# Two-layer transformer with fox, latent and memory attention and gated FFN

A Trainium2 kernel in Tile, and a series of changes to it. Each change is traced through the code, then its result is given.

The kernel runs two layers over 1024 tokens, each with attention heads, an output projection and a feed-forward part with convolution and gating. TensorE multiplies operands split into a high and a low F32R half, and ScalarE, VectorE and GpSimd split operands; ScalarE and VectorE evacuate PSUM, and VectorE and GpSimd form sums. The up projection of `FFN` computes each of 22 column chunks with seven block products into accumulators `a`, `b`, `c` and `d`, while `look` prepares operands for later products. PSUM is divided into two two-bank S tiles, one O tile and three X tiles, and `psB` hands out O on every fourth call and X otherwise. Tile dependencies order producers and consumers, and while `pin[0]` is set, `late` keeps matmuls and transposes in program order.

## The inputs

The reference program's inputs, by name, type and shape:

~~~text
x: float32 [1, 1024, 1024]
mem: float32 [1, 256, 1024]
positions: int32 [1, 1024]
norm_mix: float32 [2, 1024]
norm_ffn: float32 [2, 1024]
w_out: float32 [2, 1024, 1024]
mem_norm: float32 [1024]
w_mem_kv: float32 [1024, 512]
mem_q_gain: float32 [2, 64]
mem_k_gain: float32 [2, 64]
fox_w_in: float32 [1, 1024, 2572]
fox_b_f: float32 [1, 12]
fox_q_gain: float32 [1, 64]
fox_k_gain: float32 [1, 64]
mla_w_in: float32 [1, 1024, 672]
mla_qa_norm: float32 [1, 256]
mla_kva_norm: float32 [1, 128]
mla_w_q_up: float32 [1, 256, 1152]
mla_w_kv_up: float32 [1, 128, 1536]
mla_q_gain: float32 [1, 96]
mla_k_gain: float32 [1, 96]
moba_w_in: float32 [0, 1024, 2560]
moba_q_gain: float32 [0, 64]
moba_k_gain: float32 [0, 64]
ffn_w_up: float32 [2, 1024, 5632]
ffn_conv_w: float32 [2, 3, 5632]
ffn_conv_b: float32 [2, 5632]
ffn_w_down: float32 [2, 2816, 1024]
~~~

## The kernel

This version passes the check below. Parts that the changes do not touch are left out, as marked.

~~~python
from contextlib import ExitStack, nullcontext
import concourse.bass as bass
import concourse.tile as tile
from concourse import mybir
from concourse._compat import with_exitstack
F32 = mybir.dt.float32
F32R = mybir.dt.float32r
BF16 = mybir.dt.bfloat16
I32 = mybir.dt.int32
AF = mybir.ActivationFunctionType
OP = mybir.AluOpType
AX = mybir.AxisListType.X
PSUM = bass.MemoryType.PSUM
DRAM = bass.MemoryType.DRAM
P = 128
D = 1024
S = 1024
NT = S // P
ND = D // P
MEM = 256
NH = 12
NMH = 4
HD = 64
MIX = NH * HD
FOX_IN = 3 * MIX + NH + NMH * HD
MLA_IN = 256 + 128 + 32 + NMH * HD
QK = 96
DFF = 2816
NCH = DFF // P
EPS = 1e-6
NEG = -1e30
INV_FREQ = [float(10000.0 ** (-(2 * i) / 32)) for i in range(16)]
# ... lines 33 to 35 left out
MAGIC = 12582912.0
CAUSAL_GROUPS = [
# ... lines 38 to 44 left out
FULL_GROUPS = [
# ... lines 46 to 48 left out
CAUSAL_MAX = [
# ... lines 50 to 60 left out
FULL_MAX = [([(2 * i, 0, 256, 0, 0, 0), (2 * i + 1, 0, 256, 256, 0, 0)], 2, 2 * i) for i in range(4)]
@with_exitstack
def hybrid_kernel(ctx: ExitStack, tc: tile.TileContext, A, out):
# ... lines 64 to 67 left out
    def copy(eng, o, i):
        if eng == "a":
            nc.scalar.copy(o, i)
        elif eng == "v":
            nc.vector.tensor_copy(o, i)
        else:
            nc.gpsimd.tensor_copy(o, i)
    def sub(eng, o, a, b):
        (nc.vector if eng == "v" else nc.gpsimd).tensor_tensor(o, a, b, op=OP.subtract)
    def mul(eng, o, a, b):
        (nc.vector if eng == "v" else nc.gpsimd).tensor_tensor(o, a, b, op=OP.mult)
    def split(hi, lo, src, he="a", le="p"):
        copy(he, hi, src)
        sub(le, lo, src, hi.bitcast(F32))
    pin = [False]
    def matmul(*a, **k):
        r = nc.tensor.matmul(*a, **k)
        return late(r) if pin[0] else r
    def transpose(*a, **k):
        r = nc.tensor.transpose(*a, **k)
        return late(r) if pin[0] else r
    def mm(o, l, r, start, stop=False):
        matmul(o, l, r, start=start, stop=stop, skip_group_check=True)
    def mm3(o, terms):
        n = len(terms)
        for i, (l, r) in enumerate(terms):
            matmul(o, l, r, start=(i == 0), stop=(i == n - 1))
    psum = ctx.enter_context(tc.tile_pool(name="psum", bufs=2, space=PSUM))
    def psS():
        return psum.tile([P, 1024], F32, name="psS", tag="S", bufs=2)
    def psO():
        return psum.tile([P, 512], F32, name="psO", tag="O", bufs=1)
    def psX():
        return psum.tile([P, 512], F32, name="psX", tag="X", bufs=3)
    ps_turn = [0]
    def psB():
        ps_turn[0] = (ps_turn[0] + 1) % 4
        return psX() if ps_turn[0] else psO()
    def open_pool(name, bufs, **kw):
        return tc.alloc_tile_pool(name=name, bufs=bufs, reuse_waits="tile", **kw)
    const = open_pool("const", 1)
    small = open_pool("small", 2)
    dram = tc.alloc_tile_pool(name="dram", bufs=1, space=DRAM)
    x1_d = dram.tile([S, D], F32, name="x1")
    xr_d = dram.tile([S, D], F32, name="xr")
    g_d = dram.tile([DFF, S], F32, name="g")
    X = {}
    def late(ins):
        return tc.keep_in_program_order(ins)
    def row_bcast(t, src, n):
        late(nc.sync.dma_start(t, bass.AP(tensor=src.tensor, offset=src.offset, ap=[[0, P], [1, n]])))
    ident = const.tile([P, P], F32, name="ident")
# ... lines 120 to 122 left out
    zero1 = const.tile([P, 1], F32, name="zero1")
    nc.vector.memset(zero1, 0.0)
    warm = const.tile([P, 1], F32, name="warm")
    nc.scalar.activation(warm, zero1, AF.Square)
    ones1 = const.tile([P, 64], F32, name="ones1")
    nc.vector.memset(ones1, 1.0)
    idb = const.tile([P, P], BF16, name="idb")
    mS = const.tile([P, P], BF16, name="mS")
    mQ = const.tile([P, 256], BF16, name="mQ")
    sel4 = const.tile([4, P], F32R, name="sel4")
    VHm = const.tile([P, 2, NMH, 65], F32R, name="VHm")
    VLm = const.tile([P, 2, NMH, 64], F32R, name="VLm")
    kmem = const.tile([P, 2, MEM], F32, name="kmem")
    b_f = const.tile([P, NH], F32, name="b_f")
    g_cols = const.tile([P, 16], F32, name="g_cols")
# ... lines 138 to 152 left out
    GAINS = [("fox_q", A["fox_q_gain"][0], HD, HD ** -0.5), ("fox_k", A["fox_k_gain"][0], HD, None),
# ... lines 154 to 158 left out
    GC = {g[0]: i for i, g in enumerate(GAINS)}
    def gains():
        rows = small.tile([16, P], F32, name="g_rows", bufs=1)
        nc.vector.memset(rows, 0.0)
        for i, (key, src, n, scale) in enumerate(GAINS):
            late(nc.sync.dma_start(rows[i:i + 1, 0:n], bass.AP(tensor=src.tensor, offset=src.offset, ap=[[0, 1], [1, n]])))
        px = psX()
        transpose(px[:, 0:16], rows, ident[:16, :16])
        nc.vector.tensor_copy(g_cols, px[:, 0:16])
# ... lines 168 to 170 left out
    def gc(key, n):
        i = GC[key]
        return g_cols[0:n, i:i + 1]
    def rsqrt(ss, n, width):
        v = small.tile([P, 32], F32, name="rs_v")[:, :width]
        y = small.tile([P, 32], F32, name="rs_y", bufs=6)[:, :width]
        t = small.tile([P, 32], F32, name="rs_t")[:, :width]
# ... lines 178 to 184 left out
    def sumsq(acc, src, n):
        junk = small.tile([P, 1024], BF16, name="junk", bufs=1)
        nc.scalar.activation(junk[:, :n], src, AF.Square, accum_out=acc)
    class Norm:
        def __init__(self, src, gain):
            self.src, self.gain, self.r, self.h = src, gain, {}, {}
        def stats(self, *ts):
            ss = small.tile([P, 4], F32, name="n_ss", bufs=3)
# ... lines 193 to 197 left out
        def scale(self, t, h):
            nc.vector.scalar_tensor_tensor(h, self.src(t), self.r[t], self.gain, op0=OP.mult, op1=OP.mult)
            self.h[t] = h
# ... lines 201 to 206 left out
    AHEAD = {0: (2, 3), 2: (4, 5), 4: (6, 7)}
# ... lines 208 to 211 left out
    def slot(name="slot", dt=F32):
        return pl.slots.tile([P, 1024], dt, name=name, tag="slot")
    LATER = (8, 20, 22)
    EARLY = 6
    GEND = 0.1
    VE = "vp"
    VD = 3
    G1 = 1.5
    EARLY_W = 1
    EV = ("v", "a")
    TURN = (3, 4)
    SPAN = {"final2": 0.68, "final2m": 0.75, "max2m": (0.0, 0.75), "max2": (0.0, 0.68), "prep2": (0.25, 1.0), "prep1": (0.0, 0.2), "max1": (0.25, 0.7), "max1m": (0.25, 0.8), "final1": 0.8}
    def attention(heads, leads, offset=0, bg=None, fill={}):
        def maxpass(h):
            mA = small.tile([P, 12], F32, name="mA")
            def chunk(segs, n, col):
                px = psX()
                width = segs[0][2]
                for qt, k0, nk, off, mc, mw in segs:
                    mm(px[:, off:off + nk], h.max_q(qt), h.max_k(k0, nk), True, True)
                    if mw:
                        mm(px[:, off + mc:off + mc + mw], idb, mQ[:, :mw], False, True)
                nc.vector.tensor_reduce(mA[:, col:col + n],
                                        px[:, :n * width].rearrange("p (a b) -> p a b", a=n), axis=AX, op=OP.max)
            def final():
                if len(h.max_chunks) > 4:
                    nc.vector.tensor_tensor(mA[:, 4:8], mA[:, 4:8], mA[:, 8:12], op=OP.max)
                px = psX()
                transpose(px[:8, :P], mA[:, 0:8], ident)
                row = small.tile([8, P], F32R, name="mrow")
# ... lines 242 to 244 left out
        def score_units(h, g):
            half, parts = h.groups[g]
            state = {}
            def part(i):
# ... lines 249 to 255 left out
                if h.causal and q0 == kt * P:
                    mm(ps[:, off:off + P], idb, mS, False, True)
                if i == len(parts) - 1:
                    pend.append((h, g, *probs(ps, off + n)))
            return [lambda i=i: part(i) for i in range(len(parts))]
        def probs(ps, w):
            pf = pl.pf.tile([P, 1024], F32, name="pf")[:, :w]
            ph = pl.p.tile([P, 1024], F32R, name="ph")[:, :w]
            plo = pl.p.tile([P, 1024], F32R, name="plo", bufs=pl.nplo)[:, :w]
# ... lines 265 to 273 left out
        def av_units(h, g, ph, plo):
            half, parts = h.groups[g]
            def hi(i):
                if i == 0 and (g == 0 or h.groups[g - 1][0] != half):
                    h.o[half] = psO()
                kt, q0, n, off = parts[i]
                c0 = q0 - half * 512
                vh, vl = h.v(kt)
                o = h.o[half]
                mm(o[:65, c0:c0 + n], vh, ph[:, off:off + n], i == 0 and (g == 0 or h.groups[g - 1][0] != half))
                mm(o[:64, c0:c0 + n], vl, ph[:, off:off + n], False)
            def lo(i):
                kt, q0, n, off = parts[i]
                c0 = q0 - half * 512
                vh, vl = h.v(kt)
                mm(h.o[half][:65, c0:c0 + n], vh, plo[:, off:off + n], False, True)
                if i == len(parts) - 1 and (g == len(h.groups) - 1 or h.groups[g + 1][0] != half):
                    evacuate(h, half)
            r = range(len(parts))
            return [lambda i=i: hi(i) for i in r], [lambda: [lo(i) for i in r]]
        def evacuate(h, half):
            if half == 0:
                h.oh = slot("oh")
                if h.row % 2 == 0:
                    pl.OT[h.row // 2] = h.oh
                    pl.sum[h.row // 2] = small.tile([16, P], F32, name="sums")
            copy("a" if h.causal else pl.ev, h.oh[:65, half * 512:half * 512 + 512], h.o[half][:65])
            if half == 1:
                r, b = divmod(h.row, 2)
                nc.sync.dma_start(pl.sum[r][8 * b:8 * b + 8, :], h.oh[64:65, :])
                if b:
                    nc.sync.dma_start(pl.OT[r][64:128, :], h.oh[0:64, :])
                    later.append([LATER[0], lambda: norm1(r)])
                    later.append([LATER[1], lambda: norm2(r, 0)])
                    later.append([LATER[2], lambda: norm2(r, 1)])
        def norm1(r):
            rec = small.tile([16, P], F32, name="rec", bufs=1)
            rhl = small.tile([16, 2, P], F32R, name="rhl", bufs=1)
# ... lines 312 to 317 left out
        def norm2(r, half):
            raw = pl.OT[r]
            hs = slice(half * 512, half * 512 + 512)
            px = psX()
            mm(px, sel4, pl.rows[r][:, hs], True, True)
            mul("v", raw[:, hs], raw[:, hs], px)
# ... lines 324 to 326 left out
        n = len(heads)
        later, pend, los = [], [], []
        with tc.high_priority(offset=offset):
            pieces = heads[0].prep() + maxpass(heads[0]) + (heads[1].prep() if leads[1] == 2 else [])
# ... lines 331 to 335 left out
        def tick():
            for a in list(later):
                a[0] -= 1
                if a[0] <= 0:
                    later.remove(a)
                    a[1]()
        pl.mark = []
# ... lines 343 to 345 left out
            def add(pieces, a, b):
                side.extend((a + (b - a) * j / len(pieces), f) for j, f in enumerate(pieces))
# ... lines 348 to 387 left out
        for lo in los:
            for u in lo:
                u()
        while len(later) > 3:
            tick()
        pin[0] = False
        return [a[1] for a in sorted(later, key=lambda a: a[0])]
    class Head:
        rows_eng = "vv"
# ... lines 397 to 408 left out
    def load_T(src, Th, Tl, tl0, tl1, gcol, n, half):
        px = psX()
        for i in range(4):
            transpose(px[:n, i * P:(i + 1) * P], src(half * 4 + i), ident)
# ... lines 413 to 416 left out
    def dup(dst, src):
        nc.sync.dma_start(dst.bitcast(F32), src.bitcast(F32))
    class FoxHead(Head):
# ... lines 420 to 422 left out
        def __init__(self, h, qk, v, cum):
            self.row, self.p, self.pv, self.cum = h, qk, v, cum
        def prep(self):
# ... lines 426 to 428 left out
            QA, KA, QB, KB = self.QA, self.KA, self.QB, self.KB
            def qt(half):
                load_T(lambda t: q[:, t * P + o:t * P + o + HD], QA, QB, 0, 64, gc("fox_q", HD), HD, half)
                if half:
                    dup(QB[64:128, :], QA[0:64, :])
# ... lines 434 to 445 left out
        def v(self, kt):
            return self.vh[:, kt], self.vl[:, kt]
        def max_q(self, qt):
            return self.QA[0:66, qt * P:(qt + 1) * P]
        def max_k(self, k0, nk):
            return self.KA[0:66, k0:k0 + nk]
        def passes(self, kt, q0, n):
            ks, qs = slice(kt * P, kt * P + P), slice(q0, q0 + n)
            return [(self.KB[:, ks], self.QB[:, qs]), (self.KA[0:67, ks], self.QA[0:67, qs])]
    class MemHead(Head):
        causal = False
        mrow = 64
        groups = FULL_GROUPS
        max_chunks = FULL_MAX
        def __init__(self, h, L, mq):
            self.h, self.row, self.L, self.mq = h, NH + h, L, mq
        def prep(self):
            h = self.h
            q = self.mq[h // 2]
            if self.L:
                T = pl.qk[h // 2]
# ... lines 467 to 470 left out
            QA, KA, QB, KB = self.QA, self.KA, self.QB, self.KB
            def qt(half):
                load_T(lambda t: q[:, t, o:o + HD], QA, QB, 0, 64, gc(f"mem_q{self.L}", HD), HD, half)
                if half:
                    dup(QB[64:128, :], QA[0:64, :])
            def kt():
                g = gc(f"mem_k{self.L}", HD)
                px = psX()
                for t in range(2):
                    transpose(px[:64, t * P:(t + 1) * P], kmem[:, t, h * HD:(h + 1) * HD], ident)
# ... lines 481 to 486 left out
        def v(self, kt):
            return VHm[:, kt, self.h], VLm[:, kt, self.h]
        def max_q(self, qt):
            return self.QA[0:64, qt * P:(qt + 1) * P]
        def max_k(self, k0, nk):
            return self.KA[0:64, k0:k0 + nk]
        def passes(self, kt, q0, n):
            ks, qs = slice(kt * P, kt * P + P), slice(q0, q0 + n)
            return [(self.KB[:, ks], self.QB[:, qs]), (self.KA[0:65, ks], self.QA[0:65, qs])]
    class MlaHead(Head):
        mrow = 96
        const_rows = ((1, 96, 97),)
        def __init__(self, h):
            self.row = h
        def prep(self):
            self.qk_tiles()
            i = self.row % 2
            QA, KA, QB, KB = self.QA, self.KA, self.QB, self.KB
            grp = pl.grp[self.row // 2]
            def kt(half):
                load_T(lambda t: grp.k[:, t, i, :], KA, KB, 0, QK, gc("mla_k", QK), QK, half)
            def qt(half):
                load_T(lambda t: grp.q[:, t, i, :], QA, QB, 0, QK, gc("mla_q", QK), QK, half)
            return [lambda: kt(0), lambda: qt(0), lambda: kt(1), lambda: qt(1)]
        def v(self, kt):
            grp, i = pl.grp[self.row // 2], self.row % 2
            return grp.vh[:, kt, i], grp.vl[:, kt, i]
        def max_q(self, qt):
            return self.QA[0:96, qt * P:(qt + 1) * P]
        def max_k(self, k0, nk):
            return self.KA[0:96, k0:k0 + nk]
        def passes(self, kt, q0, n):
            ks, qs = slice(kt * P, kt * P + P), slice(q0, q0 + n)
            return [(self.KB[0:96, ks], self.QA[0:96, qs]), (self.KA[0:96, ks], self.QB[0:96, qs]),
                    (self.KA[0:97, ks], self.QA[0:97, qs])]
    def qk_tiles(pool, order, n=None):
        pl.qk, pl.nqk, pl.rows_set = [None] * (n or len(order)), 0, set()
        for i in order:
            qk_set(pool, i)
    def qk_set(pool, i):
        pl.qk[i] = [pool.tile([P, S], F32R, name=f"{nm}{i}") for nm in ("QA", "KA", "QB", "KB")]
    def out_proj(L, load_x, after, rest, raws, new_w):
        for half in range(2):
            hs = slice(half * 512, half * 512 + 512)
            W = {}
            with tc.high_priority(offset=0 if half else tc.cur_priority - pl.mark[-EARLY_W]):
                for i, r in enumerate(pl.order):
                    raw = raws.tile([P, 512], F32, name="wo_raw")
                    nc.sync.dma_start(raw, A["w_out"][L, r * P:(r + 1) * P, hs])
                    w = new_w(half, i).tile([P, 2, 512], F32R, name="wo_w")
# ... lines 537 to 540 left out
            def terms(rs, t):
                ts = slice(t * P, (t + 1) * P)
                return [u for r in rs for u in ((pl.OTs[r][0][:, ts], W[r][:, 0]), (pl.OTs[r][0][:, ts], W[r][:, 1]),
                                                (pl.OTs[r][1][:, ts], W[r][:, 0]))]
            def add(t, pb):
                nc.vector.tensor_tensor(X[t][:, hs], X[t][:, hs], pb, op=OP.add)
                if half == 1:
                    after(t)
            order = pl.order
            t0 = 0
            if half == 0:
# ... lines 552 to 561 left out
                for t in range(4):
                    for i, (l, r) in enumerate(terms(order[-1:], t)):
                        mm(pbs[t], l, r, False, i == 2)
                    add(t, pbs[t])
                t0 = 4
            for t in range(t0, NT):
                pb = psB()
                mm3(pb, terms(order, t))
                add(t, pb)
    class FFN:
        PRODUCTS = {1: ("A11", "B11", "a"), 6: ("S2", "T2", "b"), 2: ("A12", "B21", "a"), 7: ("S3", "T3", "b"),
                    5: ("S1", "T1", "c"), 4: ("A22", "T4", "d"), 3: ("S4", "B22", "c")}
        FIRST = (1, 2, 6, 7, 4, 5, 3)
        ORDER = (1, 4, 6, 5, 7, 2, 3)
        LOOK = 5
        def __init__(self, L, side):
            self.L, self.side, self.other = L, side, "left" if side == "right" else "right"
            self.rp, self.fc = open_pool("f_raw", 3, side=side), open_pool("f_const", 1, side=side)
            self.cw = self.fc.tile([P, 4, 2 * NCH], F32, name="cw")
            self.raws, self.ops, self.sums, self.GW = {}, {}, {}, {}
            for c, j in ((0, 1), (0, 0), (1, 1)):
                self.load_up(c, j)
            self.x47, self.t1, self.t2, self.x03, self.hx = (open_pool(n, 1, side=side)
                                                             for n in ("x47", "f_T1", "f_T2", "x03", "f_gain"))
            for t in range(NT):
                X[t] = (self.x03 if t < 4 else self.x47).tile([P, D], F32, name=f"x{t}")
            self.T1, self.T2 = (p.tile([P, 4, 512], F32, name="f_T") for p in (self.t1, self.t2))
            self.gain = self.hx.tile([P, D], F32, name="f_gain")
            row_bcast(self.gain, A["norm_ffn"][L], D)
            self.norm = Norm(lambda t: X[t], self.gain)
        def ready(self, t):
# ... lines 593 to 595 left out
            if t >= 4:
                u = t - 4
                b12, b22 = X[t][:, 0:512], X[t][:, 512:1024]
                sub("v", self.T1[:, u], b12, X[u][:, 0:512])
                sub("v", self.T2[:, u], b22, self.T1[:, u])
                sub("p", b12, b22, b12)
        def load_up(self, c, j):
            raw = self.rp.tile([P, ND, P], F32, name="f_raw")
            col = j * DFF + c * P
            nc.sync.dma_start(raw, A["ffn_w_up"][self.L][:, col:col + P].rearrange("(c p) j -> p c j", p=P))
            self.raws[c, j] = raw
        def blocks(self, c):
            A1, A2 = (self.raws[c, j] for j in range(2))
            return {"A11": A1[:, 0:4], "A12": A1[:, 4:8], "A21": A2[:, 0:4], "A22": A2[:, 4:8]}
        def make_sums(self, c, *names):
            b = self.blocks(c)
            s = self.sums.setdefault(c, {})
            for n in names:
                s[n] = self.sp.tile([P, 4, P], F32, name=f"f_{n}")
# ... lines 615 to 623 left out
        def make_op(self, c, k, le="p"):
            n = self.PRODUCTS[k][0]
            src = self.sums[c][n] if n[0] == "S" else self.blocks(c)[n]
            op = self.op.tile([P, 2, 4, P], F32R, name="f_op")
            split(op[:, 0], op[:, 1], src, "a", le)
            self.ops[c, k] = op
        def taps(self):
            L = self.L
            raw = self.cr.tile([P, S], F32, name="f_cv")[0:2 * NCH, 0:512].rearrange("p (a b) -> p a b", a=4)
            nc.scalar.dma_start(raw[:, 0:3, :], A["ffn_conv_w"][L].rearrange("k (c j) -> c k j", j=P))
            nc.scalar.dma_start(raw[:, 3, :], A["ffn_conv_b"][L].rearrange("(c j) -> c j", j=P))
            px = psB()
            for k in range(4):
                transpose(px[:, k * 44:(k + 1) * 44], raw[:, k, :], ident[:44, :44])
            copy("v", self.cw, px[:, :176].rearrange("p (a b) -> p a b", a=4))
        def block(self, name):
            src = {"B11": lambda t: X[t][:, 0:512], "B21": lambda t: X[t][:, 512:1024],
                   "T3": lambda t: X[t + 4][:, 0:512], "B22": lambda t: X[t + 4][:, 512:1024],
                   "T1": lambda t: self.T1[:, t], "T2": lambda t: self.T2[:, t], "T4": lambda t: self.T2[:, t]}[name]
            pool = open_pool("f_" + name, 1, side=self.other)
            self.pools.append(pool)
            B = self.B[name] = pool.tile([P, 2, 4, 512], F32R, name="f_" + name)
            for t in range(4):
                px = psB()
                for d in range(4):
                    transpose(px[:, d * P:(d + 1) * P], src(t)[:, d * P:(d + 1) * P], ident)
                px = px.rearrange("p (d i) -> p d i", d=4)
                hi, lo = (B[:, i, :, t * P:(t + 1) * P] for i in range(2))
                copy("a", hi, px)
                sub("v", lo, px, hi.bitcast(F32))
        def bank(self, acc):
            if acc not in self.acc:
                if acc in "ac":
                    self.acc[acc] = psB()
                else:
                    ab = psS()
                    self.acc.update(b=ab[:, 0:512], d=ab[:, 512:1024])
            return self.acc[acc]
        def product(self, c, k):
            n, b, acc = self.PRODUCTS[k]
            op, B, o = self.ops.pop((c, k)), self.B[b], self.bank(acc)
            fresh = acc not in self.begun
            self.begun.add(acc)
            for d in range(4):
                for i, (x, y) in enumerate(((0, 0), (0, 1), (1, 0))):
                    mm(o, op[:, x, d], B[:, y, d], fresh and d == 0 and i == 0, d == 3 and i == 2)
        def behind(self, c, k):
            acc = self.acc
            tail, head = slice(512, 1024), slice(0, 512)
            def add(o, x, y):
                nc.vector.tensor_tensor(o, x, y, op=OP.add)
            if k == 1:
                self.p1 = self.pu.tile([P, 512], F32, name="f_p1")
                copy("a", self.p1, acc["a"])
            elif k == 6:
                self.u2 = self.pu.tile([P, 512], F32, name="f_u2", bufs=1)
                add(self.u2, acc["b"], self.p1)
            elif k == 2:
                self.cg = self.cr.tile([P, S], F32, name="f_cg")
                copy("a", self.cg[:, head], acc["a"])
            elif k == 7:
                self.u3 = self.pu.tile([P, 512], F32, name="f_u3", bufs=1)
                add(self.u3, acc["b"], self.p1)
                self.cv = self.cr.tile([P, S], F32, name="f_cv")
            elif k == 3:
                add(self.cg[:, tail], acc["c"], self.u2)
            self.done.add(k)
            for need, o, x in (({7, 5}, tail, "c"), ({7, 4}, head, "d")):
                if k in need and self.done >= need:
                    add(self.cv[:, o], acc[x], self.u3)
            if k in (4, 5, 7) and self.done >= {4, 5, 7}:
                self.val = self.conv(c, 1, self.cv)
            if k == 3:
                gate = self.conv(c, 0, self.cg)
                mul("v", self.val, gate, self.val)
                self.g[c] = self.val
                self.acc, self.begun, self.done = {}, set(), set()
        def conv(self, c, j, src):
            ch, cw = j * NCH + c, self.cw
            v = self.cvp.tile([P, S], F32, name="f_v")
# ... lines 704 to 710 left out
        def store(self, c):
            nc.sync.dma_start(g_d[c * P:(c + 1) * P, :], self.g.pop(c))
        def look(self, n):
            if n >= len(self.seq):
                return
            c, k = self.seq[n]
            i = n - 7 * c
            if i == (0 if c else 2):
                self.make_sums(c, "S1", "S2")
            self.make_op(c, k)
            if i == 2:
                self.make_sums(c, "S3", "S4")
            if i == (3 if c else 4) and c + 1 < NCH:
                self.load_up(c + 1, 0)
            if i == 5 and c + 2 < NCH:
                self.load_up(c + 2, 1)
        def run(self, finish):
            self.hx.release()
            self.op, self.sp, self.pu, self.cr = (open_pool(n, b, side=self.other) for n, b in
                                                  (("f_op", 6), ("f_S", 1), ("f_pu", 2), ("f_cr", 1)))
            self.B, self.g, self.pools = {}, {}, []
            self.acc, self.begun, self.done = {}, set(), set()
            self.seq = [(c, k) for c in range(NCH) for k in (self.ORDER if c else self.FIRST)]
            self.plan_down()
            pin[0] = True
            self.look(0)
            self.block("B11")
            self.taps()
            self.look(1)
            self.block("B21")
            self.look(2)
            def negated_T4():
                for u in range(4):
                    sub("pv"[u % 2], self.T2[:, u], X[u][:, 512:1024], self.T2[:, u])
                self.x03.release()
            def last_block():
                self.block("B22")
                self.x47.release()
                self.rp2, self.cvp = (open_pool(n, b, side=self.side) for n, b in (("f_raw4", 1), ("f_v", 3)))
            first = [(lambda: self.block("T2"), lambda: self.look(3)),
                     (negated_T4, lambda: self.block("T3"), lambda: self.look(4)),
                     (lambda: self.block("T4"), self.t2.release, lambda: self.look(5), lambda: self.look(6)),
                     (lambda: self.block("T1"), self.t1.release, lambda: self.look(7)),
                     (last_block, lambda: self.look(8)),
                     (lambda: self.look(9), lambda: self.look(10)),
                     (lambda: self.look(11),)]
            for n, (c, k) in enumerate(self.seq):
                self.product(c, k)
                if n == len(self.seq) - 1:
                    break
                self.behind(c, k)
                for f in first[n] if n < 7 else (lambda: self.look(n + self.LOOK),):
                    f()
                if c and n - 7 * c == 2:
                    self.store(c - 1)
                if n == len(self.seq) - 6:
# ... lines 767 to 771 left out
                if n == len(self.seq) - 3:
                    self.dlook(1)
            for p in self.pools[::-1]:
                p.release()
            self.even, self.odd, self.op2 = (open_pool(n, b, side=self.other) for n, b in
                                             (("f_even", 1), ("f_odd", 1), ("f_op2", 4)))
            self.slots = [[pool.tile([P, S], F32, name=f"f_d{i}") for i in range(8)] for pool in (self.even, self.odd)]
# ... lines 779 to 781 left out
            for t in range(NT) if self.side == "right" else range(NT - 1, -1, -1):
                X[t] = xp.tile([P, D], F32, name=f"f_x{t}")
# ... lines 784 to 796 left out
            self.slots[0] += [self.cr.tile([P, S], F32, name=n) for n in ("f_cv", "f_cg")]
            for n, (s, k, i) in enumerate(self.dseq):
# ... lines 799 to 801 left out
                if n:
                    with urgent() if n < 4 else nullcontext():
                        self.dlook(n + 2)
            pin[0] = False
            for p in (self.op2, self.odd, self.even, self.cr, self.pu, self.sp, self.op):
                p.release()
            self.xp = xp
        def close(self):
            for p in (self.xp, self.cvp, self.rp2, self.fc, self.rp):
                p.release()
        DOWN = {1: ("A11", "B11", 0, True, (0, 0)), 5: ("S1", "T1", 1, True, (1, 1)), 6: ("S2", "T2", 0, False, (0, 1)),
                3: ("S4", "B22", 1, False, (0, 1)), 7: ("S3", "T3", 0, False, (1, 1)), 2: ("A12", "B21", 1, True, (0, 0)),
                4: ("A22", "T4", 0, False, (1, 0))}
        BLOCKS = (4, 4, 3)
        TURN = (((None, None, None, None, 0, 1, 2, 3), (4, 5, 6, 7, 8, 9, 0, 1), (4, 5, 6, 7, 8, 9)),
                (range(8), range(8), range(2, 8)))
        DS = ((("S1", "p1a"), ("S2", "p1b"), ("S3", "u3"), ("S4", "u2")),) * 2 + ((("S1", "p1a"), ("S2", "u3"), ("S3", "S4")),)
        def plan_down(self):
            self.blocks_of, c = [], 0
            for n in self.BLOCKS:
                self.blocks_of.append([c + 2 * i for i in range(n)])
                c += 2 * n
            self.dseq = [(s, k, i) for s, cs in enumerate(self.blocks_of) for k in self.DOWN for i in range(len(cs))]
            self.dops, self.dT, self.D, self.dtiles = {}, {}, {}, {}
        def sum_tile(self, n):
            if n not in self.dtiles:
                self.dtiles[n] = (self.sp.tile([P, 4, P], F32, name="f_" + n).rearrange("p a b -> p (a b)") if n[0] == "S"
                                  else self.pu.tile([P, 512], F32, name="f_" + n[:2], bufs=2 if n[0] == "p" else 1))
            return self.dtiles[n]
        def load_down(self, s, i, odd):
# ... lines 832 to 834 left out
            for j, src in enumerate((g_d, A["ffn_w_down"][self.L])):
                if c == 0 or c == 2:
                    pool = self.rp2 if c and j else self.rp
                    raw = pool.tile([P, ND, P], F32, name="f_raw").rearrange("p a b -> p (a b)")
# ... lines 839 to 843 left out
        def operand(self, s, i, name, j):
            h0, h1 = slice(0, 512), slice(512, 1024)
            e, o = (self.D.get((s, i, odd, j)) for odd in range(2))
            if name in ("A11", "B11"):
                return e[:, h0]
            if name in ("A21", "B12", "S3", "T3"):
                return e[:, h1]
            if name in ("A12", "B21"):
                return o[:, h0]
            if name in ("A22", "B22"):
                return o[:, h1]
            return self.dT[s, i, j]
        def down_sums(self, s, k, i):
            g, w = ({n: self.operand(s, i, n, j) for n in names} if k != 1 else None
                    for j, names in enumerate((("A11", "A12", "A21", "A22"), ("B11", "B12", "B21", "B22"))))
            if k == 5:
                for j in range(2):
                    self.dT[s, i, j] = self.sum_tile(self.DS[s][i][j])
            S_, T_ = (self.dT.get((s, i, j)) for j in range(2))
            if k == 5:
                nc.vector.tensor_tensor(S_, g["A21"], g["A22"], op=OP.add)
                sub("v", T_, w["B12"], w["B11"])
            elif k == 6:
                sub("v", S_, S_, g["A11"])
                sub("v", T_, w["B22"], T_)
            elif k == 3:
                sub("v", S_, g["A12"], S_)
            elif k == 7:
                sub("v", g["A21"], g["A11"], g["A21"])
                sub("v", w["B12"], w["B22"], w["B12"])
            elif k == 2:
                sub("v", T_, w["B21"], T_)
        def dsplit(self, n):
            s, k, i = self.dseq[n]
            out = []
            for j in range(2):
                src = self.operand(s, i, self.DOWN[k][j], j)
                hl = (self.op if n < 6 or n % 5 < 3 else self.op2).tile([P, 2, 4, P], F32R, name="f_op").rearrange(
# ... lines 882 to 889 left out
        def dlook(self, n):
            if n < len(self.dseq):
                self.dsplit(n)
            if 4 <= n + 2 < len(self.dseq):
                self.down_sums(*self.dseq[n + 2])
        def down(self, s, k, i, finish):
            n = self.dseq.index((s, k, i))
            N = len(self.blocks_of[s])
            aname, bname, st, start, (th, dh) = self.DOWN[k]
            if k == 1 and i == 0:
                two = [psS(), psS()]
                sets = [[t[:, a * 512:a * 512 + 512] for t in two for a in range(2)], [psB() for a in range(4)]]
                self.sets = sets[::-1] if s % 2 else sets
            last = s == len(self.blocks_of) - 1
# ... lines 904 to 922 left out
    mq0 = [l0.tile([P, NT, P], F32, name=f"mq{i}") for i in range(2)]
    cum = l0.tile([16, 2, S], F32R, name="cum")
    pl.OT, pl.sum, pl.rows = {}, {}, {}
    hp, wr, wp = open_pool("h0", 1), open_pool("w0r", 3), open_pool("w0", 10)
    Th, Tl = zip(*((hp.tile([P, ND, P], F32R, name=f"hTh{t}"), hp.tile([P, ND, P], F32R, name=f"hTl{t}"))
                   for t in range(NT)))
    fwin = A["fox_w_in"][0]
    def load_w(c, after=lambda d: None):
        W = []
        n = 256 if c == 6 else 396 if c == 0 else 384
        for d in range(ND):
            after(d)
            rows = fwin[d * P:(d + 1) * P, :]
            if c == 0:
# ... lines 937 to 944 left out
            else:
                raw = wr.tile([P, 384], F32, name="w_raw")
# ... lines 947 to 951 left out
            w = wp.tile([P, 2, 396], F32R, name="w_w")
# ... lines 953 to 955 left out
    def project(W, t):
        n = W[0][0].shape[1]
        pb = psB()
        mm3(pb[:, :n], [u for d in range(ND) for u in ((Th[t][:, d], W[d][0]), (Th[t][:, d], W[d][1]),
                                                       (Tl[t][:, d], W[d][0]))])
        return pb
# ... lines 962 to 964 left out
    def load_x(t):
        late(nc.sync.dma_start(xt[t], x_d[t * P:(t + 1) * P, :]))
# ... lines 967 to 969 left out
    fz = small.tile([P, NT, NH], F32, name="fz", bufs=1)
    QKV = []
    def pair(c, W, extra=()):
        extra = list(extra)
        q, k, v = slot("q"), slot("k"), slot("v")
        ss = small.tile([P, NT, 4], F32, name="ss")
# ... lines 976 to 1001 left out
    class Memory:
# ... lines 1003 to 1010 left out
        def stats(self):
            self.norm.stats(0, 1)
            for t in range(2):
                self.norm.scale(t, self.xm[t])
        def apply(self, t):
            if t == 0:
                self.mT = [[slot("mT", F32R).rearrange("p (c i) -> p c i", c=ND) for t in range(2)] for i in range(2)]
            self.norm.apply(t, self.mT[0][t], self.mT[1][t])
# ... lines 1019 to 1031 left out
        def finish(self):
            pb = [self.ps[:, t * 512:(t + 1) * 512] for t in range(2)]
            ss = small.tile([P, 2, NMH], F32, name="m_ss", bufs=1)
# ... lines 1035 to 1045 left out
        def pieces(self):
            return ([lambda t=t: self.apply(t) for t in range(2)] + [lambda c=c: self.products(c) for c in range(ND)] +
                    [self.finish])
    def gates():
        z = small.tile([P, NT, NH], F32, name="z", bufs=1)
        nc.vector.tensor_tensor(z, fz, b_f[:, None, :].to_broadcast([P, NT, NH]), op=OP.add)
        lf = small.tile([P, NT, NH], F32, name="lf", bufs=1)
# ... lines 1053 to 1074 left out
    def mem_q_norm(ssm, tiles, t0=0, n=NT, eng="pp"):
        r = rsqrt(ssm[:, t0:t0 + n].rearrange("p t h -> p (t h)"), HD, n * NMH).rearrange("p (t h) -> p t h", t=n)
        for i in range(2):
            mqv = tiles[i][:, t0:t0 + n].rearrange("p t (h d) -> p t h d", h=2)
            mul(eng[i], mqv, mqv, r[:, :, 2 * i:2 * i + 2, None].to_broadcast([P, n, 2, HD]))
    norm0.scale(0, slot("ht"))
    W = load_w(0, lambda d: norm0.apply(0, Th[0], Tl[0]) if d == 4 else None)
# ... lines 1082 to 1088 left out
    W = load_w(1)
    pair(1, W, memory.pieces())
    W = load_w(2)
    pair(2, W, [gates, gains])
    W = load_w(3)
    for c in range(3, 6):
        pair(c, W)
        W = load_w(c + 1)
    ssm = small.tile([P, NT, NMH], F32, name="ssm")
# ... lines 1098 to 1106 left out
    for p in (wp, wr, hp):
        p.release()
    qkp, vp = open_pool("qk0", 1), open_pool("v0", 3)
    pl.pf, pl.p, pl.nplo = open_pool("pf0", 2), open_pool("p0", 3), 3
    def vtile():
        vh = vp.tile([P, NT, 65], F32R, name="vh")
        vl = vp.tile([P, NT, 64], F32R, name="vl")
        nc.vector.tensor_copy(vh[:, :, 64], ones1[:, 0:NT])
        return vh, vl
    pl.vtile = vtile
    pl.OTs = {}
    def split_out(r):
        hi, lo = slot("oth", F32R), slot("otl", F32R)
        split(hi, lo, pl.OT[r], "a", "v" if r % 2 else "p")
        pl.OTs[r] = (hi, lo)
# ... lines 1122 to 1127 left out
    for p in (pl.p, pl.pf, vp, qkp, l0):
        p.release()
    ffn = FFN(0, "right")
    def load_x0():
        for t in range(NT):
            nc.sync.dma_start(X[t], x_d[t * P:(t + 1) * P, :])
    pl.order = list(range(8))
    raws, wp = open_pool("wo_r", 2), open_pool("wo", 12)
    out_proj(0, load_x0, ffn.ready, rest, raws, lambda half, i: wp)
    wp.release()
    raws.release()
    slots.release()
    p_fin = []
    def spill(t):
        nc.sync.dma_start(x1_d[t * P:(t + 1) * P, :], X[t])
        p_fin.append(tc.cur_priority)
    ffn.run(spill)
    l1 = open_pool("l1", 1)
    kr = l1.tile([P, NT, 32], F32, name="kr")
    cos = l1.tile([P, NT, 16], F32, name="cos")
    sin = l1.tile([P, NT, 16], F32, name="sin")
# ... lines 1149 to 1152 left out
    def early(p):
        return tc.high_priority(offset=max(tc.cur_priority - p, 0))
    def xt1():
        return xtp.tile([P, D], F32, name="xt1")
    Th, Tl, lat, xt = {}, {}, {}, {}
    for t in range(2):
        Th[t], Tl[t] = hp.tile([P, ND, P], F32R, name="h1Th"), hp.tile([P, ND, P], F32R, name="h1Tl")
    with early(ffn.p_tail):
        xt[0] = xt1()
        gain1 = xtp.tile([P, D], F32, name="gain1", bufs=1)
        row_bcast(gain1, A["norm_mix"][1], D)
        W = []
        for d in range(ND):
            raw = ffn.rp.tile([P, ND, P], F32, name="f_raw").rearrange("p a b -> p (a b)")[:, :N1 + N2]
            nc.sync.dma_start(raw, mwin[d * P:(d + 1) * P, :])
            w = w1.tile([P, 2, N1 + N2], F32R, name="w1_w")
# ... lines 1169 to 1182 left out
    LTh = lt.tile([P, 3, S], F32R, name="LTh")
    LTl = lt.tile([P, 3, S], F32R, name="LTl")
# ... lines 1185 to 1187 left out
    def angles():
        t_ = tmp.tile([P, 768], F32, name="ang", tag="t")
        pos_i = small.tile([P, NT], I32, name="pos_i", bufs=1)
        src = A["positions"]
        nc.scalar.dma_start(pos_i, bass.AP(tensor=src.tensor, offset=src.offset, ap=[[1, P], [P, NT], [1, 1]]))
        pos = small.tile([P, NT], F32, name="pos", bufs=1)
# ... lines 1194 to 1208 left out
    def rope(x, n, t0, nt):
# ... lines 1210 to 1212 left out
        y = tmp.tile([P, 768], F32, name="rope", tag="t")[:, :4 * nt * n * 16].rearrange(
# ... lines 1214 to 1220 left out
    class Group:
        def __init__(self, g):
            self.g = g
            pl.grp[g] = self
        def begin(self):
            g = self.g
            raw = tmp.tile([P, 768], F32, name="g_raw", tag="t")[:, :640]
# ... lines 1228 to 1230 left out
            self.w = gw.tile([P, 2, 640], F32R, name="g_w")
            split(self.w[:, 0], self.w[:, 1], raw, "a", "p")
            gp, vp = gpools[g % 2], vpools[min(g % 3, 1)]
            self.q = gp.tile([P, NT, 2, QK], F32, name="gq")
            self.k = gp.tile([P, NT, 2, QK], F32, name="gk")
            self.vh = vp.tile([P, NT, 2, 65], F32R, name="g_vh")
            self.vl = vp.tile([P, NT, 2, 64], F32R, name="g_vl")
            nc.vector.tensor_copy(self.vh[:, :, :, 64], ones1[:, 0:16].rearrange("p (a b) -> p a b", a=NT))
            self.ss = small.tile([P, 2, NT, 2], F32, name="g_ss", bufs=2)
        def project(self, u):
            wh, wl = self.w[:, 0], self.w[:, 1]
            t2 = slice(2 * u, 2 * u + 2)
            pq, pk = psX(), psX()
            for i in range(2):
                ts = slice((2 * u + i) * P, (2 * u + i + 1) * P)
                mm3(pq[:, i * 192:(i + 1) * 192],
                    [m for c in range(2) for m in
                     ((LTh[:, c, ts], wh[:, c * 192:c * 192 + 192]), (LTh[:, c, ts], wl[:, c * 192:c * 192 + 192]),
                      (LTl[:, c, ts], wh[:, c * 192:c * 192 + 192]))])
            copy("a", self.q[:, t2].rearrange("p t h d -> p (t h d)"), pq[:, :384])
            for i in range(2):
                ts = slice((2 * u + i) * P, (2 * u + i + 1) * P)
# ... lines 1253 to 1258 left out
        def squares(self, i):
            ts = slice(i * 4, i * 4 + 4)
            for j, T, n in ((0, self.k, 64), (1, self.q, QK)):
                sq = tmp.tile([P, 768], F32, name="sq", tag="t")[:, :8 * n].rearrange("p (t h d) -> p t h d", t=4, h=2)
                mul("p", sq, T[:, ts, :, 0:n], T[:, ts, :, 0:n])
                nc.vector.tensor_reduce(self.ss[:, j, ts], sq, axis=AX, op=OP.add)
        def rotate(self, i):
            rope(self.q[:, i * 4:i * 4 + 4, :, 64:96], 2, i * 4, 4)
# ... lines 1267 to 1275 left out
        def norm(self, j):
            return rsqrt(self.ss[:, j].rearrange("p t h -> p (t h)"), QK, 16).rearrange("p (t h) -> p t h", t=NT)
# ... lines 1278 to 1290 left out
    def load_t(t):
        xt[t] = xt1()
        nc.sync.dma_start(xt[t], x1_d[t * P:(t + 1) * P, :])
    ssl = small.tile([P, 2, NT], F32, name="ssl", bufs=1)
    ss_kr = small.tile([P, NT], F32, name="ss_kr", bufs=1)
    ssm = small.tile([P, NT, NMH], F32, name="ssm")
    mq1 = [slot("mq1").rearrange("p (t j) -> p t j", t=NT) for i in range(2)]
    def h1(t):
        Th[t], Tl[t] = Th[t % 2], Tl[t % 2]
        norm1.apply(t, Th[t], Tl[t])
# ... lines 1301 to 1306 left out
    def latents(t0):
        r = [rsqrt(ssl[:, i, t0:t0 + 2], n, 2) for i, n in enumerate((256, 128))]
        for t in (t0, t0 + 1):
            for i, (a, b) in enumerate(((0, 256), (256, 384))):
                nc.vector.tensor_scalar(lat[t][:, a:b], lat[t][:, a:b], r[i][:, t - t0:t - t0 + 1], None, op0=OP.mult)
# ... lines 1312 to 1373 left out
    ORDER = [12, 13, 14, 15, 0, 1, 2, 3, 4, 5, 6, 7, 8, 9, 10, 11]
# ... lines 1375 to 1377 left out
    def spread(pieces, a, b):
        for j, f in enumerate(pieces):
            i, x = divmod(a + (b - a) * j / len(pieces), 1.0)
            bg.setdefault(int(i), []).append((x, f))
# ... lines 1382 to 1391 left out
    def split_out(r):
        n = len(pl.OTs)
        if n < 4:
            hl = late_pools[0].tile([P, 2, S], F32R, name="ot")
# ... lines 1396 to 1405 left out
        def flush():
            pl.split_out = split_out
            for r in ready[5:]:
                split_out(r)
# ... lines 1410 to 1422 left out
    def load_x1():
        for t in range(NT):
            nc.sync.dma_start(X[t], x1_d[t * P:(t + 1) * P, :])
# ... lines 1426 to 1434 left out
_INS = ['x', 'mem', 'positions', 'norm_mix', 'norm_ffn', 'w_out', 'mem_norm', 'w_mem_kv', 'mem_q_gain', 'mem_k_gain',
        'fox_w_in', 'fox_b_f', 'fox_q_gain', 'fox_k_gain', 'mla_w_in', 'mla_qa_norm', 'mla_kva_norm', 'mla_w_q_up',
        'mla_w_kv_up', 'mla_q_gain', 'mla_k_gain', 'ffn_w_up', 'ffn_conv_w', 'ffn_conv_b', 'ffn_w_down']
_OUT = ((1, 1024, 1024), 'float32')
def kernel(**inputs):
# ... lines 1440 to 1446 left out
    for name in _INS:
        a = _np.ascontiguousarray(inputs[name])
        arrays[f"in_{name}_dram"] = a
        args[name] = nc.dram_tensor(f"in_{name}_dram", a.shape, _mybir.dt.from_np(a.dtype), kind="ExternalInput").ap()
    out = nc.dram_tensor("out_0_dram", _OUT[0], _mybir.dt.from_np(_np.dtype(_OUT[1])), kind="ExternalOutput").ap()
# ... lines 1452 to 1456 left out
~~~

## The check

Each version is built for the chip and then run in the instruction-level simulator with its race detector on. The run must end, and the outputs must be finite and agree with the reference within bounds. A version can fail by a data race (a PSUM bank conflict among them), a semaphore race, a deadlock, NaN or inf, wrong values, a read of memory that it has not written, or a refusal by the build. The simulator fills memory that was never written with NaN and refuses most reads of bytes that still belong to an earlier tile. Tile gives a tile its slot at its first write; tiles of one tag take their slots in the order in which the code first writes them, while other ready work may be reordered; a deadlock over slots is found when the kernel is built.

## Change 1, to the kernel above

~~~diff
--- before.py
+++ after.py
@@ -643,23 +643,24 @@
             pool = open_pool("f_" + name, 1, side=self.other)
             self.pools.append(pool)
             B = self.B[name] = pool.tile([P, 2, 4, 512], F32R, name="f_" + name)
-            for t in range(4):
-                px = psB()
+            def piece(t):
+                px = psX()
                 for d in range(4):
                     transpose(px[:, d * P:(d + 1) * P], src(t)[:, d * P:(d + 1) * P], ident)
                 px = px.rearrange("p (d i) -> p d i", d=4)
                 hi, lo = (B[:, i, :, t * P:(t + 1) * P] for i in range(2))
                 copy("a", hi, px)
                 sub("v", lo, px, hi.bitcast(F32))
+            return [lambda t=t: piece(t) for t in range(4)]
         def bank(self, acc):
             if acc not in self.acc:
                 if acc in "ac":
-                    self.acc[acc] = psB()
+                    self.acc[acc] = psB() if self.g else psO()
                 else:
                     ab = psS()
                     self.acc.update(b=ab[:, 0:512], d=ab[:, 512:1024])
             return self.acc[acc]
-        def product(self, c, k):
+        def product(self, c, k, between=()):
             n, b, acc = self.PRODUCTS[k]
             op, B, o = self.ops.pop((c, k)), self.B[b], self.bank(acc)
             fresh = acc not in self.begun
@@ -667,6 +668,8 @@
             for d in range(4):
                 for i, (x, y) in enumerate(((0, 0), (0, 1), (1, 0))):
                     mm(o, op[:, x, d], B[:, y, d], fresh and d == 0 and i == 0, d == 3 and i == 2)
+                for f in between[d:d + 1]:
+                    f()
         def behind(self, c, k):
             acc = self.acc
             tail, head = slice(512, 1024), slice(0, 512)
@@ -734,33 +737,30 @@
             self.plan_down()
             pin[0] = True
             self.look(0)
-            self.block("B11")
+            for f in self.block("B11"):
+                f()
             self.taps()
             self.look(1)
-            self.block("B21")
             self.look(2)
             def negated_T4():
                 for u in range(4):
                     sub("pv"[u % 2], self.T2[:, u], X[u][:, 512:1024], self.T2[:, u])
                 self.x03.release()
-            def last_block():
-                self.block("B22")
+            def last_pools():
                 self.x47.release()
                 self.rp2, self.cvp = (open_pool(n, b, side=self.side) for n, b in (("f_raw4", 1), ("f_v", 3)))
-            first = [(lambda: self.block("T2"), lambda: self.look(3)),
-                     (negated_T4, lambda: self.block("T3"), lambda: self.look(4)),
-                     (lambda: self.block("T4"), self.t2.release, lambda: self.look(5), lambda: self.look(6)),
-                     (lambda: self.block("T1"), self.t1.release, lambda: self.look(7)),
-                     (last_block, lambda: self.look(8)),
-                     (lambda: self.look(9), lambda: self.look(10)),
-                     (lambda: self.look(11),)]
+            blocks = ("B21", "T2", "T3", "T4", "T1", "B22")
+            after = {1: negated_T4, 3: self.t2.release, 4: self.t1.release, 5: last_pools}
+            looks = ((3,), (4,), (5, 6), (7,), (8,), (9, 10), (11,))
             for n, (c, k) in enumerate(self.seq):
-                self.product(c, k)
+                self.product(c, k, self.block(blocks[n]) if n < len(blocks) else ())
+                if n in after:
+                    after[n]()
                 if n == len(self.seq) - 1:
                     break
                 self.behind(c, k)
-                for f in first[n] if n < 7 else (lambda: self.look(n + self.LOOK),):
-                    f()
+                for m in looks[n] if n < 7 else (n + self.LOOK,):
+                    self.look(m)
                 if c and n - 7 * c == 2:
                     self.store(c - 1)
                 if n == len(self.seq) - 6:
~~~

The change spreads each block's transposes through the preceding product as pieces in `psX` tiles, and gives accumulators `a` and `c` a `psO` tile whenever `self.g` is empty, `psB` otherwise. Two things are to be checked: whether each block is fully written before the product that reads it, and whether `a` and `c` of one chunk never need the single `O` slot at once.

`FIRST` is (1, 2, 6, 7, 4, 5, 3), so the products at n = 1 to 6 read `B21`, `T2`, `T3`, `T4`, `T1` and `B22`, the entries of `blocks` in order. The product at n issues all four pieces of `blocks[n]`, one after each d, and the product at n + 1 reads them. Every block is written before its reader.

In chunk 0, `a` ends with k = 2 before `c` starts with k = 5. From chunk 1 on, `self.g` holds the previous chunk at k = 1, so `a` calls `psB`. `self.store(c - 1)` empties it after the third product, so `c` calls `psO`. `ps_turn` thus moves one step per chunk, and within four chunks `a` draws O.

There `ORDER` runs 1, 4, 6, 5, 7, 2, 3. The first matmul of k = 5 waits for the single O slot, held by `a` until `copy("a", self.cg[:, head], acc["a"])` after k = 2. `pin[0]` keeps k = 2 behind k = 5, so the circle closes.

Verdict: it deadlocks.

Result: the version deadlocked.

~~~text
DeadlockException: Deadlock detected!
Tile f_S1_7639 (needed by I-7641, InstTensorTensor from kernel.py::617) is waiting for a slot of tag 'f_S1' (without tag= or offset=, a tile's tag is its name) of pool 'f_S' (bufs=1); all of that tag's slots are held by f_S1_7496.
Tile psO_7504 (needed by I-7505, InstMatmult from kernel.py::84) is waiting for a slot of tag 'O' of pool 'psum' (bufs=1); all of that tag's slots are held by psO_7446.
Tile f_op_7541 (needed by I-7542, InstTensorCopy from kernel.py::70) is waiting for a slot of tag 'f_op' (without tag= or offset=, a tile's tag is its name) of pool 'f_op' (bufs=6); all of that tag's slots are held by f_op_7419, f_op_7443, f_op_7461, f_op_7479, f_op_7500, f_op_7517.
[cut]
~~~

## Change 2, to the kernel above

~~~diff
--- before.py
+++ after.py
@@ -643,14 +643,15 @@
             pool = open_pool("f_" + name, 1, side=self.other)
             self.pools.append(pool)
             B = self.B[name] = pool.tile([P, 2, 4, 512], F32R, name="f_" + name)
-            for t in range(4):
-                px = psB()
+            def piece(t):
+                px = psX()
                 for d in range(4):
                     transpose(px[:, d * P:(d + 1) * P], src(t)[:, d * P:(d + 1) * P], ident)
                 px = px.rearrange("p (d i) -> p d i", d=4)
                 hi, lo = (B[:, i, :, t * P:(t + 1) * P] for i in range(2))
                 copy("a", hi, px)
                 sub("v", lo, px, hi.bitcast(F32))
+            return [lambda t=t: piece(t) for t in range(4)]
         def bank(self, acc):
             if acc not in self.acc:
                 if acc in "ac":
@@ -659,7 +660,7 @@
                     ab = psS()
                     self.acc.update(b=ab[:, 0:512], d=ab[:, 512:1024])
             return self.acc[acc]
-        def product(self, c, k):
+        def product(self, c, k, between=()):
             n, b, acc = self.PRODUCTS[k]
             op, B, o = self.ops.pop((c, k)), self.B[b], self.bank(acc)
             fresh = acc not in self.begun
@@ -667,6 +668,8 @@
             for d in range(4):
                 for i, (x, y) in enumerate(((0, 0), (0, 1), (1, 0))):
                     mm(o, op[:, x, d], B[:, y, d], fresh and d == 0 and i == 0, d == 3 and i == 2)
+                for f in between[d:d + 1]:
+                    f()
         def behind(self, c, k):
             acc = self.acc
             tail, head = slice(512, 1024), slice(0, 512)
@@ -734,33 +737,30 @@
             self.plan_down()
             pin[0] = True
             self.look(0)
-            self.block("B11")
+            for f in self.block("B11"):
+                f()
             self.taps()
             self.look(1)
-            self.block("B21")
             self.look(2)
             def negated_T4():
                 for u in range(4):
                     sub("pv"[u % 2], self.T2[:, u], X[u][:, 512:1024], self.T2[:, u])
                 self.x03.release()
-            def last_block():
-                self.block("B22")
+            def last_pools():
                 self.x47.release()
                 self.rp2, self.cvp = (open_pool(n, b, side=self.side) for n, b in (("f_raw4", 1), ("f_v", 3)))
-            first = [(lambda: self.block("T2"), lambda: self.look(3)),
-                     (negated_T4, lambda: self.block("T3"), lambda: self.look(4)),
-                     (lambda: self.block("T4"), self.t2.release, lambda: self.look(5), lambda: self.look(6)),
-                     (lambda: self.block("T1"), self.t1.release, lambda: self.look(7)),
-                     (last_block, lambda: self.look(8)),
-                     (lambda: self.look(9), lambda: self.look(10)),
-                     (lambda: self.look(11),)]
+            blocks = ("B21", "T2", "T3", "T4", "T1", "B22")
+            after = {1: negated_T4, 3: self.t2.release, 4: self.t1.release, 5: last_pools}
+            looks = ((3,), (4,), (5, 6), (7,), (8,), (9, 10), (11,))
             for n, (c, k) in enumerate(self.seq):
-                self.product(c, k)
+                self.product(c, k, self.block(blocks[n]) if n < len(blocks) else ())
+                if n in after:
+                    after[n]()
                 if n == len(self.seq) - 1:
                     break
                 self.behind(c, k)
-                for f in first[n] if n < 7 else (lambda: self.look(n + self.LOOK),):
-                    f()
+                for m in looks[n] if n < 7 else (n + self.LOOK,):
+                    self.look(m)
                 if c and n - 7 * c == 2:
                     self.store(c - 1)
                 if n == len(self.seq) - 6:
~~~

The change turns `block` into four pieces in `psX` tiles, issued between the matmul groups of the preceding `product`, and moves the pool releases behind those products. Two things are to be checked: whether the pieces can always get an `X` slot while `psB` accumulators stay open, and whether `negated_T4` and each release follow the last piece that reads the old data.

Tag X has three slots, and the pieces call `psX` directly, leaving `ps_turn` alone. In chunk 0, `a` is open from n = 0 to `behind` at n = 1, and `c` from n = 5 to n = 6. At most one `psB` accumulator is open beside pieces, so at least two X slots remain. A piece's `copy` and `sub` free its slot after its own transposes and wait for no later matmul. The Trainium skill's PSUM page confines a first matmul's clear to one 2 KiB bank; a [P, 512] F32 tile is one bank, so the transposes leave the open sum intact. In later chunks, which have no pieces, `a` and `c` take neighbouring turns, so at most one draws O.

The `T2` pieces issue within n = 1, and `after[1]` then overwrites `self.T2` and releases `x03`, whose last readers are those same subtractions, behind the `B21` pieces of n = 0. `T4` pieces precede `self.t2.release` at n = 3, `T1` pieces precede `self.t1.release` at n = 4, and `B22` pieces precede `last_pools` at n = 5. That call also precedes the `behind` that uses `self.cvp`.

Verdict: it passes the check.

Result: the version passed the check.

## Change 3, on top of change 2

~~~diff
--- before.py
+++ after.py
@@ -655,7 +655,7 @@
         def bank(self, acc):
             if acc not in self.acc:
                 if acc in "ac":
-                    self.acc[acc] = psB()
+                    self.acc[acc] = psB() if self.later else psO()
                 else:
                     ab = psS()
                     self.acc.update(b=ab[:, 0:512], d=ab[:, 512:1024])
@@ -731,7 +731,7 @@
             self.hx.release()
             self.op, self.sp, self.pu, self.cr = (open_pool(n, b, side=self.other) for n, b in
                                                   (("f_op", 6), ("f_S", 1), ("f_pu", 2), ("f_cr", 1)))
-            self.B, self.g, self.pools = {}, {}, []
+            self.B, self.g, self.pools, self.later = {}, {}, [], False
             self.acc, self.begun, self.done = {}, set(), set()
             self.seq = [(c, k) for c in range(NCH) for k in (self.ORDER if c else self.FIRST)]
             self.plan_down()
@@ -753,6 +753,7 @@
             after = {1: negated_T4, 3: self.t2.release, 4: self.t1.release, 5: last_pools}
             looks = ((3,), (4,), (5, 6), (7,), (8,), (9, 10), (11,))
             for n, (c, k) in enumerate(self.seq):
+                self.later = c > 0
                 self.product(c, k, self.block(blocks[n]) if n < len(blocks) else ())
                 if n in after:
                     after[n]()
~~~

The change makes `bank` take `psO` for accumulators `a` and `c` in the first chunk and `psB` in later chunks, selected by a new flag `self.later`. Two things are to be checked: whether the first chunk's `a` is evacuated before `c` needs the single `O` slot, and whether the shifted `ps_turn` sequence leaves every later `psB` user a slot that can become free.

In chunk 0, `self.later` is False and `FIRST` is (1, 2, 6, 7, 4, 5, 3). Accumulator `a` takes O at n = 0. Its last matmuls are those of k = 2 at n = 1, and its two readers are the `copy` calls into `self.p1` and `self.cg[:, head]`, both issued by then. Accumulator `c` first needs O at n = 5, four products later. Nothing that frees `a` stands behind that matmul, so the slot passes on. The pieces meanwhile have all three X slots.

From chunk 1 on, `a` calls `psB` at k = 1 and `c` at k = 5, two neighbouring values of `ps_turn`. Only value 0 selects O, so the pair holds one O and one X or two X, whatever the starting value. `blocks` ends at n = 5, so no piece competes there. If the first such `a` draws O, it waits for the last `add` that reads chunk 0's `c`, which precedes it. `down` takes `psB` four times in a row, which is one O and three X at any phase, and `taps` evacuates its tile within itself. In `out_proj`, `add` reads each `pb` right after its `mm3`. The shift starves none of them.

Verdict: it passes the check.

Result: the version passed the check.

## Change 4, on top of change 3

~~~diff
--- before.py
+++ after.py
@@ -655,7 +655,7 @@
         def bank(self, acc):
             if acc not in self.acc:
                 if acc in "ac":
-                    self.acc[acc] = psB() if self.later else psO()
+                    self.acc[acc] = psB()
                 else:
                     ab = psS()
                     self.acc.update(b=ab[:, 0:512], d=ab[:, 512:1024])
~~~

The change makes `bank` take `psB()` for accumulators `a` and `c` in every chunk, leaving `self.later` assigned but unread there. Two things are to be checked: whether the first chunk's transpose pieces can proceed in the `X` slots left when `psB` puts an accumulator in `psX`, and whether the `ps_turn` sequence never makes two open accumulators need the single `O` slot.

Chunk 0 runs products 1, 2, 6, 7, 4, 5, 3. Accumulator `a` is open at n = 0 and n = 1 until `copy("a", self.cg[:, head], acc["a"])`; `c` is open at n = 5 and n = 6. Their spans do not meet, so beside the pieces of n = 0 to 5 at most one accumulator sits in X, and at least two of the three X slots serve the pieces. Each piece writes one tile with four transposes, and its `copy` and `sub` then free it without waiting for any later matmul, so the pinned PE order moves on.

The pieces call `psX`, which leaves `ps_turn` unchanged, and `taps` makes one `psB` call before the loop. After it, the `psB` calls of `bank` alternate between `a` and `c`. In `ORDER` both are open from k = 5 to k = 2, with neighbouring turns t and t + 1 modulo 4, and only turn 0 is O, so one of them at most holds it. The next chunk's `a` starts after the matmuls of k = 3, and the last `add` that reads `c` depends on nothing behind them. The O slot comes free for each of these accumulators.

Verdict: it passes the check.

Result: the version passed the check.
